# Start-up and input-mixer schedule: x loads issued from two queues, first weight piece converted on VectorE, statistics transpose and weight splits reordered across ACT, DVE and PE

A Trainium2 kernel in raw Bass, reviewed for correctness before it was run.

## The reference

~~~python
import jax, jax.numpy as jnp
from jax import lax
import numpy as np
D_MODEL = 1024
BATCH = 1
SEQ = 256
DEPTH = 2
N_A_LAYERS = DEPTH // 2
N_B_LAYERS = DEPTH - N_A_LAYERS
CONV_WIDTH = 3
D_FF = ((8 * D_MODEL // 3 + 127) // 128) * 128
HEAD_DIM = 128
N_HEADS = D_MODEL // HEAD_DIM
BLOCK_SIZE = 256
TOP_K_BLOCKS = 3
Q_CHUNK = 128
EPS = 1e-6
kernel_name = "yoco_shortconv_moba_convffn"
def rmsnorm(x, g):
    xf = x.astype(jnp.float32)
    y = xf * lax.rsqrt(jnp.mean(xf * xf, axis=-1, keepdims=True) + EPS)
    return (y * g.astype(jnp.float32)).astype(x.dtype)
def causal_dwconv(x, w):
    c = x.shape[-1]
    return lax.conv_general_dilated(
        x, w[:, None, :].astype(x.dtype), window_strides=(1,),
        padding=[(CONV_WIDTH - 1, 0)], dimension_numbers=("NWC", "WIO", "NWC"),
        feature_group_count=c)
def short_conv_mixer(h, w_in, w_conv, w_out):
    bg, cg, xv = jnp.split(h @ w_in, 3, axis=-1)
    return (bg * causal_dwconv(cg * xv, w_conv)) @ w_out
def conv_ffn(h, w_up, w_conv, b_conv, w_down):
    g, u = jnp.split(h @ w_up, 2, axis=-1)
    g = causal_dwconv(g, w_conv) + b_conv.astype(h.dtype)
    return (jax.nn.silu(g) * u) @ w_down
def alibi_slopes(n_heads):
    return jnp.asarray([2.0 ** (-8.0 * (i + 1) / n_heads) for i in range(n_heads)], dtype=jnp.float32)
def shared_kv(x, kv_norm, w_kv):
    b, s, _ = x.shape
    h = rmsnorm(x, kv_norm)
    k, v = jnp.split(h @ w_kv, 2, axis=-1)
    n_blocks = -(-s // BLOCK_SIZE)
    pad = n_blocks * BLOCK_SIZE - s
    def to_blocks(t):
        t = t.reshape(b, s, N_HEADS, HEAD_DIM).transpose(0, 2, 1, 3)
        t = jnp.pad(t, ((0, 0), (0, 0), (0, pad), (0, 0)))
        return t.reshape(b, N_HEADS, n_blocks, BLOCK_SIZE, HEAD_DIM)
    k_blocks, v_blocks = to_blocks(k), to_blocks(v)
    k_mean = jnp.mean(k_blocks.astype(jnp.float32), axis=3)
    return k_blocks, v_blocks, k_mean
def moba_attention(q, k_blocks, v_blocks, k_mean):
    b, h, s, dh = q.shape
    n_blocks = k_blocks.shape[2]
    n_chunks = s // Q_CHUNK
    k_eff = min(TOP_K_BLOCKS, n_blocks)
    scale = dh ** -0.5
    slopes = alibi_slopes(h)[None, :, None, None]
    bi = jnp.arange(b)[:, None, None, None]
    hi = jnp.arange(h)[None, :, None, None]
    offs = jnp.arange(BLOCK_SIZE, dtype=jnp.int32)
    kbs = k_eff * BLOCK_SIZE
    def chunk(c):
        start = c * Q_CHUNK
        q_c = lax.dynamic_slice_in_dim(q, start, Q_CHUNK, axis=2)
        pos_q = start + jnp.arange(Q_CHUNK, dtype=jnp.int32)
        own = start // BLOCK_SIZE
        gate = jnp.einsum("bhqd,bhnd->bhqn", q_c.astype(jnp.float32), k_mean)
        gate = jnp.where(jnp.arange(n_blocks) < own, gate, -jnp.inf)
        _, idx = lax.top_k(gate, k_eff)
        sel_valid = idx < own
        k_sel = k_blocks[bi, hi, idx]
        v_sel = v_blocks[bi, hi, idx]
        s_sel = jnp.einsum("bhqd,bhqjsd->bhqjs", q_c, k_sel).astype(jnp.float32) * scale
        dist_sel = (pos_q[None, None, :, None, None] - (idx[..., None] * BLOCK_SIZE + offs)).astype(jnp.float32)
        s_sel = jnp.where(sel_valid[..., None], s_sel - slopes[..., None] * dist_sel, -jnp.inf)
        k_own = lax.dynamic_index_in_dim(k_blocks, own, axis=2, keepdims=False)
        v_own = lax.dynamic_index_in_dim(v_blocks, own, axis=2, keepdims=False)
        s_own = jnp.einsum("bhqd,bhsd->bhqs", q_c, k_own).astype(jnp.float32) * scale
        dist_own = pos_q[:, None] - (own * BLOCK_SIZE + offs)[None, :]
        s_own = jnp.where(dist_own >= 0, s_own - slopes * dist_own.astype(jnp.float32), -jnp.inf)
        logits = jnp.concatenate([s_sel.reshape(b, h, Q_CHUNK, kbs), s_own], axis=-1)
        p = jax.nn.softmax(logits, axis=-1)
        p_sel = p[..., :kbs].reshape(b, h, Q_CHUNK, k_eff, BLOCK_SIZE).astype(q.dtype)
        p_own = p[..., kbs:].astype(q.dtype)
        return (jnp.einsum("bhqjs,bhqjsd->bhqd", p_sel, v_sel)
                + jnp.einsum("bhqs,bhsd->bhqd", p_own, v_own))
    outs = lax.map(chunk, jnp.arange(n_chunks, dtype=jnp.int32))
    return outs.transpose(1, 2, 0, 3, 4).reshape(b, h, s, dh)
def setup_inputs(seed: int = 0) -> dict:
    key = jax.random.key(seed)
    ks = jax.random.split(key, 16)
    D, F = D_MODEL, D_FF
    def nrm(k, shape, fan_in):
        return jax.random.normal(k, shape, jnp.float32) * (fan_in ** -0.5)
    def gain(k, shape):
        return 1.0 + 0.05 * jax.random.normal(k, shape, jnp.float32)
    return {
        "x": jax.random.normal(ks[0], (BATCH, SEQ, D), jnp.float32),
        "norm_mix": gain(ks[1], (DEPTH, D)),
        "norm_ffn": gain(ks[2], (DEPTH, D)),
        "ffn_w_up": nrm(ks[3], (DEPTH, D, 2 * F), D),
        "ffn_conv": nrm(ks[4], (DEPTH, CONV_WIDTH, F), CONV_WIDTH),
        "ffn_conv_b": 0.01 * jax.random.normal(ks[5], (DEPTH, F), jnp.float32),
        "ffn_w_down": nrm(ks[6], (DEPTH, F, D), F),
        "a_w_in": nrm(ks[7], (N_A_LAYERS, D, 3 * D), D),
        "a_conv": nrm(ks[8], (N_A_LAYERS, CONV_WIDTH, D), CONV_WIDTH),
        "a_w_out": nrm(ks[9], (N_A_LAYERS, D, D), D),
        "kv_norm": gain(ks[10], (D,)),
        "w_kv": nrm(ks[11], (D, 2 * D), D),
        "b_w_q": nrm(ks[12], (N_B_LAYERS, D, D), D),
        "b_w_o": nrm(ks[13], (N_B_LAYERS, D, D), D),
        "final_norm": gain(ks[14], (D,)),
    }
def reference(x, norm_mix, norm_ffn, ffn_w_up, ffn_conv, ffn_conv_b, ffn_w_down,
              a_w_in, a_conv, a_w_out, kv_norm, w_kv, b_w_q, b_w_o, final_norm):
    b, s, d = x.shape
    k_blocks = v_blocks = k_mean = None
    for i in range(DEPTH):
        h = rmsnorm(x, norm_mix[i])
        if i < N_A_LAYERS:
            x = x + short_conv_mixer(h, a_w_in[i], a_conv[i], a_w_out[i])
        else:
            j = i - N_A_LAYERS
            q = (h @ b_w_q[j]).reshape(b, s, N_HEADS, HEAD_DIM).transpose(0, 2, 1, 3)
            o = moba_attention(q, k_blocks, v_blocks, k_mean)
            x = x + o.transpose(0, 2, 1, 3).reshape(b, s, d) @ b_w_o[j]
        x = x + conv_ffn(rmsnorm(x, norm_ffn[i]), ffn_w_up[i], ffn_conv[i], ffn_conv_b[i], ffn_w_down[i])
        if i == N_A_LAYERS - 1:
            k_blocks, v_blocks, k_mean = shared_kv(x, kv_norm, w_kv)
    return rmsnorm(x, final_norm)
_drawn_inputs = setup_inputs
def setup_inputs(seed=0):
    import zlib
    import numpy as np
    out = dict(_drawn_inputs(seed))
    spreads = {}
    factors = {'ffn_conv_b': 8.0, 'kv_norm': 3.929}
    for name, (base, spread) in spreads.items():
        noise = np.random.default_rng([zlib.crc32(name.encode()), seed]).standard_normal(out[name].shape)
        drawn = base * np.exp(spread * noise) if base else spread * noise
        out[name] = __import__('jax').numpy.asarray(drawn.astype(out[name].dtype))
    for name, factor in factors.items():
        out[name] = (out[name] * factor).astype(out[name].dtype)
    return out
~~~

## The kernel before

This version passed the check below.

Parts that the change does not touch are left out, as marked.

~~~python
from contextlib import ExitStack
import concourse.bass as bass
from concourse import mybir
F32 = mybir.dt.float32
F32R = mybir.dt.float32r
ALU = mybir.AluOpType
ACT = mybir.ActivationFunctionType
AX_X = mybir.AxisListType.X
P = 128
EPS = 1e-6
RAW = 6
SPLIT = 3
MASKED = -1e30
def slot_order(D, F):
    units = F // 256
    order = []
    for i in range(D // 256):
        order += [("a_w_in", 0, D + 256 * i, False), ("a_w_in", 0, 2 * D + 256 * i, False)]
    order += [("a_w_in", 0, 256 * i, False) for i in range(D // 256)]
    order += [("a_w_out", 0, 256 * i, True) for i in range(D // 256)]
    def ffn(l):
        pieces = []
# ... lines 23 to 33 left out
def build(nc, x, x_columns, weights, params, norm_ffn, final_norm, out, F, TAPS):
    _, S, D = x.shape
    KD = D // P
    NH = D // P
    UNITS = F // (2 * P)
    FT = F // P
    COLS = KD * 256
    SCALE = float(P) ** -0.5
    SLOPE = [2.0 ** (-8.0 * (h + 1) / NH) for h in range(NH)]
    assert S == 2 * P and D == 1024 and UNITS * 2 * P == F and COLS == 2 * D and UNITS % 4 == 3
    A_IN, A_B, A_OUT = 0, KD, KD + KD // 2
    FFN = [A_OUT + KD // 2, 0]
# ... lines 46 to 49 left out
    SLOTS = FFN[1] + 3 * UNITS
    assert tuple(weights.shape) == (SLOTS, P, COLS)
    LOOPED = 4
    TURN = 3 * LOOPED
    TURNS = (UNITS - 3) // LOOPED
    assert TURN % RAW == 0 and TURN % SPLIT == 0
    AHEAD = [FFN[0] + 1, V0 + 1, FFN[1] + 1]
    SPARE = SPLIT
# ... lines 58 to 86 left out
    with ExitStack() as ctx:
        def sb(name, shape, dt=F32):
            return ctx.enter_context(nc.sbuf_tensor(name, shape, dt))
        def sem(name):
            return ctx.enter_context(nc.semaphore(name))
# ... lines 92 to 138 left out
        pair = [ctx.enter_context(nc.psum_tensor(f"pair{i}", [P, 2, 512], F32)) for i in range(2)]
        acc = [[ctx.enter_context(nc.psum_tensor(f"acc{t}{h}", [P, 512], F32)) for h in range(2)] for t in range(2)]
# ... lines 141 to 235 left out
        tail_scaled = sem("tail_scaled")
        def split_slot(s):
            return wgt[:, 0, place(s), :], wgt[:, 1, place(s), :]
        STAT = [0, 1, 2, 2, 3, 4]
        GAIN = {1: norm_ffn[0], 4: norm_ffn[1], 5: final_norm}
        HID = [hA, hA, hA, hB, hA]
        LAST = [A_OUT + KD // 2 - 1, FFN[0] + 3 * UNITS - 1, O0 + KD // 2 - 1, FFN[1] + 3 * UNITS - 1]
        GAINED = [1, 4, 5]
# ... lines 244 to 246 left out
            return hidden(n if n < 3 else n - 1, t, h)
        def by_feature(t, h):
            return normed[:, t, 512 * h:512 * h + 512].rearrange("p (k n) -> p k n", k=4)
        def step4(n, t, h):
            return 4 * n + 2 * t + h + 1
        def a_turn(i, b):
            return 2 * i + b + 1
        def f_turn(l, j, b):
            return 2 * (l * (UNITS - 1) + j - 1) + b + 1
        def head_bank(h):
            return pair[0][:, h % 2, :] if h >= NH - 2 else acc[h // 2 % 2][h % 2][:]
        TAIL = 640
        late = [pair[g][:, 0, 0:256] for g in range(2)]
        def split_kq(part, i):
            return part[:, i // 2 % 2, i % 2, :].rearrange("p (e n) -> p e n", e=2)
        block = ctx.enter_context(nc.Block())
        @block.sync
        def _(sp):
            def load(s):
                if s >= RAW:
                    sp.wait_ge(w_lo_ready, s - RAW + 1)
                if s == AHEAD[2] + RAW:
                    sp.wait_ge(ahead_rest, 1)
                sp.dma_start(raw[:, s % RAW, :], weights[s]).then_inc(landed[s % RAW], 16)
            def load_half(s, g, landing):
                part = slice(g * COLS // 2, (g + 1) * COLS // 2)
                sp.dma_start(raw[:, s, part], weights[s, :, part]).then_inc(landing, 16)
            def x_part(q):
                part = slice(KD + D // 2 * q if q else 0, KD + D // 2 * (q + 1))
                sp.dma_start(begin[:, part], x_columns[:, part]).then_inc(x_T_in[q], 16)
            def quarter(s, q):
                part = slice(q * COLS // 4, (q + 1) * COLS // 4)
                landing = landed[s] if q == 3 else (first_landed, second_landed)[s][q]
                sp.dma_start(raw[:, s, part], weights[s, :, part]).then_inc(landing, 16)
            def x_tile(t):
                sp.dma_start(xs[:, t, :], x_rows[:, t, :]).then_inc(x_in[t], 16)
            for q in range(2):
                x_part(q)
                quarter(0, q)
                quarter(1, q)
            for q in (2, 3):
                x_part(q)
                quarter(0, q)
            for q in (2, 3):
                quarter(1, q)
            load_half(2, 0, third_landed)
            x_tile(0)
            load_half(2, 1, landed[2])
            x_tile(1)
            sp.dma_start(par[:], params).then_inc(par_in, 16)
            load_half(3, 0, fourth_landed)
            load_half(3, 1, landed[3])
            for s in range(4, SLOTS):
                load(s)
            for h in range(2):
                sp.wait_ge(normed_ready, hidden(5, 0, h))
                sp.dma_start(out_rows[:, 0, 512 * h:512 * h + 512],
                             normed[:, 0, 512 * h:512 * h + 512]).then_inc(stored, 16)
            sp.wait_ge(tail_scaled, 1)
            sp.dma_start(out_rows[:, 1, 0:TAIL], normed[:, 1, 0:TAIL]).then_inc(stored, 16)
            sp.wait_ge(stored, 64)
        @block.gpsimd
        def _(pool):
# ... lines 310 to 343 left out
        def _(act):
            def hi(s, turn=None):
                act.wait_ge(landed[s % RAW], after(16 * (s // RAW + 1), turn, 16 * (TURN // RAW)))
                if s >= SPLIT:
                    act.wait_ge(slot_done, after(before(s) + 1, turn, TURN))
                act.activation(split_slot(s)[0], raw[:, s % RAW, :], ACT.Copy).then_inc(w_hi_ready, 2 if s + 1 in AHEAD else 1)
            def hi_ahead(o):
                s = AHEAD[o]
                act.wait_ge(landed[s % RAW], 16 * (s // RAW + 1))
                if o == 2:
                    act.wait_ge(slot_done, O0)
                act.activation(split_slot(s)[0], raw[:, s % RAW, :], ACT.Copy).then_inc(ahead_hi, 1)
            def square(z, t, h):
                part = xs[:, t, 512 * h:512 * h + 512]
# ... lines 358 to 364 left out
            def start_hi(k):
                act.wait_ge(x_T_in[k // 2], 16)
                act.activation(hA[:, 0, k, :], x_T0[:, k, :], ACT.Copy, scale=g_par[:, k:k + 1]).then_inc(start_hi_ready, 1)
            def h_hi(n, t, h):
                if n == 2:
# ... lines 370 to 374 left out
                part = by_feature(t, h) if n in (2, 3) else tr[h].rearrange("p (k n) -> p k n", k=4)
                act.activation(HID[n][:, 0, 4 * h:4 * h + 4, P * t:P * t + P], part, ACT.Copy).then_inc(h_hi_ready, 1)
            def load_gain(n):
                if n > 1:
# ... lines 379 to 396 left out
            def shared_boundary():
# ... lines 398 to 405 left out
                act.wait_ge(x_new, step4(1, 1, 1))
                act.activation(normed[:, 1, 512:], xs[:, 1, 512:], ACT.Copy, scale=rstd[:, 1:2]).then_inc(late_normed, 1)
                for h in range(2):
                    h_hi(2, 1, h)
            def copy_opening(s, t, o, r):
                if t:
                    act.wait_ge(slot_done, s + 2)
                else:
                    act.wait_ge(rows_done, r)
                act.activation(opening[:, t, :], by_rows[t], ACT.Copy).then_inc(opening_copied, 1)
            def tap_zero(l, j, gate, turn=None):
                g = glu[:, j % 2]
# ... lines 418 to 427 left out
            def acts(U, j, turn=None):
                act.wait_ge(act_full, after(U + 1, turn, LOOPED))
                act.activation(act_hi[:, j % 4], glu[:, j % 2], ACT.Copy).then_inc(act_hi_ready, 1)
            def unit(l, j, turn=None):
                s, U = gate_slot(l, j), l * UNITS + j
                if j >= 3:
                    hi(s + 2, turn)
                act.wait_ge(slot_done, after(s + 1, turn, TURN))
                if U:
                    act.wait_ge(conv_op, after(4 * U, turn, 4 * LOOPED))
                act.activation(whole[:, 0], cross[0], ACT.Copy).then_inc(f_cross, 1)
                hi(s + 3, turn)
                act.wait_ge(f_sum, after(f_turn(l, j, 0), turn, 2 * LOOPED))
                tap_zero(l, j, whole[:, 0], turn)
                silu(U, j, turn)
                act.wait_ge(slot_done, after(s + 2, turn, TURN))
                act.wait_ge(act_full, after(U, turn, LOOPED))
                act.activation(whole[:, 1], cross[1], ACT.Copy).then_inc(f_cross, 1)
                hi(s + 4, turn)
                acts(U, j, turn)
# ... lines 448 to 465 left out
            def exp(h):
                e = h % 2
                act.wait_ge(nbias_ready, h + 1)
                for t, cols in ((0, slice(0, 128)), (1, slice(128, 384))):
                    act.activation(logits[:, e, cols], logits[:, e, cols], ACT.Exp, bias=nbias[:, e, t:t + 1],
                                   scale=SCALE, accum_out=psums[:, e, t:t + 1]).then_inc(exp_ready, 1)
            def kq_copy(i):
                act.wait_ge(slot_done, KQ0 + i + 1)
                if i >= 2:
                    act.wait_ge(kq_lo_ready, i - 1)
                else:
                    act.wait_ge(h_lo_ready, hidden(3, 1, i))
                act.activation(whole[:, i % 2], cross[i % 2], ACT.Copy).then_inc(kq_cross, 1)
            def kq(i):
                act.wait_ge(kq_sum, i + 1)
                act.activation(kq_first[:, i // 2 % 2, i % 2], whole[:, i % 2, :, 0:P], ACT.Copy).then_inc(kq_full_ready, 1)
                tok = slice(P if i % 2 else 0, S)
                act.activation(split_kq(kq_hi, i)[:, :, tok], whole[:, i % 2, :, tok], ACT.Copy).then_inc(kq_hi_ready, 1)
            def v(q, t):
                if t:
                    act.wait_ge(slot_done, V0 + 2 * q + 2)
                else:
                    act.wait_ge(rows_done, 2 + q)
                dst = (v_hi, v_own)[t]
                act.activation(dst[:, 512 * q:512 * q + 512], by_rows[t], ACT.Copy).then_inc(v_hi_ready, 1)
            def first_pieces_hi():
                act.wait_ge(first_landed[0], 16)
                for k in range(2):
                    part = slice(256 * k, 256 * k + 256)
                    act.activation(split_slot(0)[0][:, part], raw[:, 0, part], ACT.Copy).then_inc(first_hi if k else first_piece, 1)
            def quarter_hi(s, q):
                act.wait_ge(landed[s] if q == 3 else (first_landed, second_landed)[s][q], 16)
                part = slice(q * COLS // 4, (q + 1) * COLS // 4)
                act.activation(split_slot(s)[0][:, part], raw[:, s, part],
                               ACT.Copy).then_inc(w_hi_ready if q == 3 else (first_hi, second_hi)[s], 1)
            def half_hi(s, g):
                act.wait_ge(landed[s] if g else (third_landed, fourth_landed)[s - 2], 16)
                part = slice(g * COLS // 2, (g + 1) * COLS // 2)
                act.activation(split_slot(s)[0][:, part], raw[:, s, part],
                               ACT.Copy).then_inc(w_hi_ready if g else (third_hi, fourth_hi)[s - 2], 1)
            act.wait_ge(warmed, 1)
            act.activation(mx[:, 0, :], warm_tile[:, 0:2], ACT.Copy).then_inc(table_loaded, 1)
            start_hi(0)
            start_hi(1)
            first_pieces_hi()
            quarter_hi(1, 0)
            start_hi(2)
            start_hi(3)
            for s in range(2):
                quarter_hi(s, 1)
            for q in (2, 3):
                start_hi(2 * q)
                start_hi(2 * q + 1)
                quarter_hi(0, q)
            for q in (2, 3):
                quarter_hi(1, q)
            def mixer_cross(i, b):
                if i < KD // 2:
                    act.wait_ge(slot_done, A_IN + 2 * i + b + 1)
                    if i:
                        act.wait_ge(*((a_conv_done, 2 * i) if b else (cx_ready, i)))
                else:
                    act.wait_ge(slot_done, A_B + 2 * (i - KD // 2) + b + 1)
                    k = 2 * (i - KD // 2) + b
                    act.wait_ge(*((gated, k - 1) if k >= 2 else (a_conv_done, KD) if k else (cx_ready, KD // 2)))
                act.activation(a_whole[:, b], cross[b], ACT.Copy).then_inc(a_cross, 1)
            mixer_cross(0, 0)
            half_hi(2, 0)
            square(0, 0, 0)
            square(0, 0, 1)
            half_hi(2, 1)
            mixer_cross(0, 1)
            square(0, 1, 0)
            square(0, 1, 1)
            half_hi(3, 0)
            half_hi(3, 1)
            act.wait_ge(inv_T, 1)
            act.activation(inv_all, acc[0][0][:, 0:S], ACT.Copy).then_inc(inv_all_ready, 1)
            hi(4)
            for i in range(1, KD // 2):
                mixer_cross(i, 0)
                hi(2 * i + 3)
                mixer_cross(i, 1)
                hi(2 * i + 4)
            def mixed(i):
                act.wait_ge(gated, i + 1)
                act.activation(mix_hi[:, 2 * i:2 * i + 2, :], conv_out[:, 2 * i:2 * i + 2, :],
                               ACT.Copy).then_inc(mix_hi_ready, 1)
            for k in range(KD // 2):
                mixer_cross(KD // 2 + k // 2, k % 2)
                if k < KD // 2 - 1:
                    hi(A_B + k + 3)
                mixed(k)
                if k == KD // 2 - 2:
# ... lines 560 to 585 left out
            def heads_probs(p):
                for e in range(2):
                    act.wait_ge(probs_T, 2 * p + e + 1)
                    bank = head_bank(2 * p + e)
                    act.activation(pt_own[:, e, :], bank[:, 256:384], ACT.Copy).then_inc(pt_own_ready, 1)
                    act.activation(pt_hi[:, e, :], bank[:, 0:256], ACT.Copy).then_inc(pt_hi_ready, 1)
            def heads_mixed(p):
                for e in range(2):
                    act.wait_ge(heads_out, 2 * p + e + 1)
                    act.activation(mix_hi[:, 2 * p + e, :], head_bank(2 * p + e)[:, 0:256], ACT.Copy).then_inc(mix_hi_ready, 1)
            for p in range(NH // 2 - 1):
                kq_copy(2 * p + 2)
# ... lines 598 to 617 left out
            def last_boundary():
                def scale_first(h):
                    cols = slice(512 * h, 512 * h + 512)
                    act.wait_ge(gained, step4(GAINED.index(5), 0, h))
                    act.activation(normed[:, 0, cols], normed[:, 0, cols], ACT.Copy, scale=rstd[:, 0:1]).then_inc(normed_ready, 1)
                for h in range(2):
                    square(4, 0, h)
# ... lines 625 to 632 left out
                scale_first(1)
                act.wait_ge(slot_done, LAST[3] + 1)
                square_late(1)
                act.wait_ge(rstd_ready, 10)
                act.wait_ge(gained, step4(GAINED.index(5), 1, 2))
                act.activation(normed[:, 1, TAIL:], normed[:, 1, TAIL:], ACT.Copy, scale=rstd[:, 1:2]).then_inc(tail_normed, 1)
                act.wait_ge(tail_normed, 1)
                act.dma_start(out_rows[:, 1, TAIL:], normed[:, 1, TAIL:]).then_inc(stored, 16)
            last_boundary()
        @block.vector
        def _(dve):
            def lo(s, turn=None):
                dve.wait_ge(w_hi_ready, after(s + 1, turn, TURN))
                whi, wlo = split_slot(s)
                dve.tensor_tensor(wlo, raw[:, s % RAW, :], whi.bitcast(F32),
                                  ALU.subtract).then_inc(w_lo_ready, 2 if s + 1 in AHEAD else 1)
            def lo_half(s, g):
                dve.wait_ge(w_hi_ready, s + 1)
                whi, wlo = [w[:, g * COLS // 2:(g + 1) * COLS // 2] for w in split_slot(s)]
                ins = dve.tensor_tensor(wlo, raw[:, s % RAW, g * COLS // 2:(g + 1) * COLS // 2], whi.bitcast(F32), ALU.subtract)
                if g:
                    ins.then_inc(w_lo_ready, 1)
            def lo_ahead(o):
                dve.wait_ge(ahead_hi, o + 1)
                cols = slice(0, COLS // 2 if o == 2 else COLS)
                whi, wlo = [w[:, cols] for w in split_slot(AHEAD[o])]
                dve.tensor_tensor(wlo, raw[:, AHEAD[o] % RAW, cols], whi.bitcast(F32), ALU.subtract).then_inc(ahead_lo, 1)
            def residual(r, t, h):
                dve.wait_ge(*((slot_done, LAST[r] + 1) if t and h else (acc_done, 3 * r + 2 * t + h + 1)))
                part = xs[:, t, 512 * h:512 * h + 512]
                if r:
# ... lines 664 to 775 left out
            def ffn(l):
# ... lines 777 to 789 left out
                if l == 0:
                    lo_ahead(1)
                    lo(V0)
            def a_whole_sum(i, b):
                dve.wait_ge(a_cross, a_turn(i, b))
                dve.tensor_tensor(a_whole[:, b], a_whole[:, b], main[b], ALU.add).then_inc(a_sum, 1)
            c_all, cx = a_whole[:, 0], a_whole[:, 1]
            def c_times_x(i):
                dve.wait_ge(a_sum, a_turn(i, 1))
                dve.wait_ge(c_scaled, i + 1)
                dve.tensor_tensor(cx, c_all, cx, ALU.mult).then_inc(cx_ready, 1)
            def conv_taps(i, halves=(0, 1)):
                dve.wait_ge(cx_ready, i + 1)
                for e in halves:
# ... lines 804 to 831 left out
            def v(q):
                dve.wait_ge(v_hi_ready, 2 * q + 1)
                cols = slice(512 * q, 512 * q + 512)
                dve.tensor_tensor(v_lo[:, cols], by_rows[0], v_hi[:, cols].bitcast(F32),
                                  ALU.subtract).then_inc(v_lo_ready, 1)
# ... lines 837 to 844 left out
                dve.wait_ge(max_ready, 2 * h + 2)
                dve.tensor_scalar(nbias[:, e, :], mx[:, e, :], -SCALE, None, ALU.mult).then_inc(nbias_ready, 1)
            def normal_probs(h):
                e = h % 2
                dve.wait_ge(exp_ready, 2 * h + 2)
                dve.reciprocal(rinv[:, e, :], psums[:, e, :]).then_inc(rinv_ready, 1)
                dve.wait_ge(rinv_ready, h + 1)
                for t, cols in ((0, slice(0, 128)), (1, slice(128, 384))):
                    dve.tensor_scalar(logits[:, e, cols], logits[:, e, cols], rinv[:, e, t:t + 1], None,
                                      ALU.mult).then_inc(probs_ready, 1)
            def start_lo(k):
                dve.wait_ge(start_hi_ready, k + 1)
                dve.scalar_tensor_tensor(out=hA[:, 1, k, :], in0=x_T0[:, k, :], scalar=g_par[:, k:k + 1],
                                         in1=hA[:, 0, k, :].bitcast(F32), op0=ALU.mult,
                                         op1=ALU.subtract).then_inc(start_lo_ready, 1)
            def quarter_lo(s, q):
                dve.wait_ge(*((w_hi_ready, s + 1) if q == 3 else ((first_hi, second_hi)[s], q + 1)))
                part = slice(q * COLS // 4, (q + 1) * COLS // 4)
                whi, wlo = [w[:, part] for w in split_slot(s)]
                dve.tensor_tensor(wlo, raw[:, s, part], whi.bitcast(F32),
                                  ALU.subtract).then_inc(w_lo_ready if q == 3 else (first_lo, second_lo)[s], 1)
            def half_lo(s, g):
                dve.wait_ge(*((w_hi_ready, s + 1) if g else ((third_hi, fourth_hi)[s - 2], 1)))
                part = slice(g * COLS // 2, (g + 1) * COLS // 2)
                whi, wlo = [w[:, part] for w in split_slot(s)]
                dve.tensor_tensor(wlo, raw[:, s, part], whi.bitcast(F32),
                                  ALU.subtract).then_inc(w_lo_ready if g else (third_lo, fourth_lo)[s - 2], 1)
            dve.memset(warm_tile[:], 1.0).then_inc(warmed, 1)
            for q in range(2):
                start_lo(2 * q)
                start_lo(2 * q + 1)
                quarter_lo(0, q)
                quarter_lo(1, q)
            for q in (2, 3):
                start_lo(2 * q)
                start_lo(2 * q + 1)
                quarter_lo(0, q)
            for q in (2, 3):
                quarter_lo(1, q)
            a_whole_sum(0, 0)
            half_lo(2, 0)
            mean_square(0, 0)
            half_lo(2, 1)
            a_whole_sum(0, 1)
            mean_square(0, 1)
            dve.wait_ge(ms_full, 2)
            dve.reciprocal(inv_ms[:], msq[:, :, 1]).then_inc(inv_ready, 1)
            half_lo(3, 0)
            half_lo(3, 1)
            c_times_x(0)
            dve.wait_ge(par_in, 16)
            conv_taps(0, (0,))
            for i in range(1, KD // 2):
                a_whole_sum(i, 0)
                conv_taps(i - 1, (1,))
                lo(2 * i + 2)
                lo(2 * i + 3)
                a_whole_sum(i, 1)
                c_times_x(i)
                conv_taps(i, (0,))
            conv_taps(KD // 2 - 1, (1,))
            lo(KD + 2)
            for k in range(KD // 2):
                gate_a(k)
                if k < KD // 2 - 1:
                    lo(A_B + k + 3)
                mixed(k)
                if k == KD // 2 - 2:
                    lo_ahead(0)
            lo(A_OUT + 2)
            lo(A_OUT + 3)
            lo(A_OUT + 4)
            boundary(0, 1)
            ffn(0)
# ... lines 919 to 921 left out
            v(0)
            lo(V0 + 3)
            feature_scale(3, 0)
            feature_scale(3, 1)
            lo(KQ0)
            v(1)
            h_lo(3, 0)
# ... lines 929 to 975 left out
            def last_boundary():
                def gain_late(g):
                    cols = slice(512 + 256 * g, 768 + 256 * g)
                    dve.tensor_tensor(normed[:, 1, cols], late[g], gain[:, cols], ALU.mult).then_inc(gained, 1)
                dve.wait_ge(slot_done, LAST[3] - 1)
                for g in range(2):
                    dve.tensor_tensor(late[g], xs[:, 1, 512 + 256 * g:768 + 256 * g], acc[1][1][:, 256 * g:256 * g + 256],
# ... lines 983 to 1006 left out
        def _(pe):
            def split_matmul(dst, parts, first, last):
                (sh, sl), (mh, ml) = parts
                pe.matmul(dst, sh, mh, start=first, stop=False)
                pe.matmul(dst, sh, ml, start=False, stop=False)
                return pe.matmul(dst, sl, mh, start=False, stop=last)
            def onto(dst, parts):
                (sh, sl), (mh, ml) = parts
                pe.matmul(dst, sh, mh, start=False, stop=False, skip_group_check=True)
                pe.matmul(dst, sh, ml, start=False, stop=False, skip_group_check=True)
                return pe.matmul(dst, sl, mh, start=False, stop=False, skip_group_check=True)
            def wait_slot(s, turn=None):
                if s in AHEAD:
                    pe.wait_ge(ahead_lo, AHEAD.index(s) + 1)
                    if s == AHEAD[2]:
                        pe.wait_ge(ahead_rest, 1)
                    return
                pe.wait_ge(w_lo_ready, after(s + 1, turn, TURN))
            def project(s, b, hid, halves, turn=None):
                whi, wlo = split_slot(s)
                def both(e, first):
                    for k in range(KD):
                        w = slice(256 * k + P * e, 256 * k + P * e + P)
                        last = pe.matmul(pair[b][:, e, :].rearrange("p (a n) -> p a n", a=2), whi[:, w], hid[:, :, k, :],
                                         start=first and k == 0, stop=not first and k == KD - 1, skip_group_check=not first)
                    return last
                def narrow(e, first):
                    for k in range(KD):
                        w = slice(256 * k + P * e, 256 * k + P * e + P)
                        last = pe.matmul(pair[b][:, e, 0:S], wlo[:, w], hid[:, 0, k, :],
                                         start=first and k == 0, stop=k == KD - 1)
                    return last
                for turn_of, run in enumerate((narrow, both) if b else (both, narrow)):
                    if run is narrow:
                        wait_slot(s, turn)
                    for e in halves:
                        last = run(e, turn_of == 0)
                return last
            def part_both(s, b, ks):
                whi = split_slot(s)[0]
                for e in range(2):
                    for k in ks:
                        w = slice(256 * k + P * e, 256 * k + P * e + P)
                        pe.matmul(pair[b][:, e, :].rearrange("p (a n) -> p a n", a=2), whi[:, w], hA[:, :, k, :],
                                  start=k == 0, stop=False)
            def part_narrow(s, b, ks):
                wlo = split_slot(s)[1]
                for e in range(2):
                    for k in ks:
                        w = slice(256 * k + P * e, 256 * k + P * e + P)
                        last = pe.matmul(pair[b][:, e, 0:S], wlo[:, w], hA[:, 0, k, :], start=False, stop=k == KD - 1)
                return last
            def rows_of_two(s, t, n=None, late=None):
                tok = slice(P * t, P * t + P)
                a, b = sorted((place(s), place(s + 1)))
                dst = by_rows[t].rearrange("p (s n) -> p s n", s=2)
# ... lines 1063 to 1076 left out
                return last
            def accumulate(s, left, t, e, first=False, closes=None):
                ah, al = [part[:, P * t:P * t + P] for part in left[e]]
                wh, wl = [[w[:, D * e + 512 * h:D * e + 512 * h + 512] for h in range(2)] for w in split_slot(s)]
# ... lines 1081 to 1103 left out
            def finish_last(sA, leftA, ready_A, leftB, ready_B):
# ... lines 1105 to 1116 left out
                for g in range(2):
                    for s, left in ((sA, leftA), (sB, leftB)):
                        whi, wlo = split_slot(s)
                        for e in range(2):
                            act_parts = [part[:, P:2 * P] for part in left[e]]
                            w = slice(D * e + 512 + 256 * g, D * e + 768 + 256 * g)
                            last = onto(late[g], (act_parts, (whi[:, w], wlo[:, w])))
                    last.then_inc(*((slot_done, 2) if g else (tail_done, 1)))
            def finish(sA, leftA, ready_A, leftB, ready_B, n):
                sB = sA + 1
# ... lines 1127 to 1134 left out
                for e in range(2):
                    last = accumulate(sA, leftA, 1, e)
                last.then_inc(slot_done, 1)
                accumulate_half(sB, leftB, 1, 0).then_inc(acc_done, 1)
                transposes(n, 0)
                accumulate_half(sB, leftB, 1, 1).then_inc(slot_done, 1)
            def open_two(s, n):
                wait_slot(s)
                wait_slot(s + 1)
                rows_of_two(s, 0, n, lambda: transposes(n, 1)).then_inc(rows_done, 1)
                rows_of_two(s, 1, n).then_inc(slot_done, 2)
            def turn_opening(o, t):
                pe.wait_ge(opening_copied, 2 * o + t + 1)
# ... lines 1148 to 1153 left out
            def two_after_opening(s, o):
# ... lines 1155 to 1157 left out
                turn_opening(o, 1)
                project(s, 0, hA, (1,)).then_inc(slot_done, 1)
                wide_slot(s + 1, 1, hA)
            def wide_slot(s, b, hid, turn=None):
                if b:
                    wait_slot(s, turn)
                else:
                    pe.wait_ge(w_hi_ready, after(s + 1, turn, TURN))
                project(s, b, hid, (0, 1), None if b else turn).then_inc(slot_done, 1)
            def deep_slot(s, left, first=False, turn=None, closes=None):
                wait_slot(s, turn)
                for t in range(2):
                    for e in range(2):
                        last = accumulate(s, left, t, e, first=(first and e == 0), closes=closes if t and e else None)
                last.then_inc(slot_done, 1)
            def mix_pair(i):
                return [(mix_hi[:, 2 * i + e, :], mix_lo[:, 2 * i + e, :]) for e in range(2)]
# ... lines 1175 to 1181 left out
            def down(l, j, turn=None):
                U = l * UNITS + j - 2
                pe.wait_ge(act_lo_ready, after(U + 1, turn, LOOPED))
                deep_slot(gate_slot(l, j) + 2, act_pair(j - 2), first=(j == 2), turn=turn, closes=1 if l and j == UNITS - 1 else None)
            def ffn(l, n):
# ... lines 1187 to 1195 left out
                U = l * UNITS + j
# ... lines 1197 to 1206 left out
            def quarter(s, q):
                for k in (2 * q, 2 * q + 1):
                    if s == q == k == 0:
                        pe.wait_ge(first_piece, 1)
                    else:
                        pe.wait_ge(*((w_hi_ready, s + 1) if q == 3 else ((first_hi, second_hi)[s], q + 1)))
                    pe.wait_ge(start_lo_ready, k + 1)
                    part_both(s, s, (k,))
                pe.wait_ge(*((w_lo_ready, s + 1) if q == 3 else ((first_lo, second_lo)[s], q + 1)))
                return part_narrow(s, s, (2 * q, 2 * q + 1))
            def half_both(s, g):
                pe.wait_ge(*((w_hi_ready, s + 1) if g else ((third_hi, fourth_hi)[s - 2], 1)))
                part_both(s, s - 2, range(4 * g, 4 * g + 4))
            def half_narrow(s, g):
                pe.wait_ge(*((w_lo_ready, s + 1) if g else ((third_lo, fourth_lo)[s - 2], 1)))
                return part_narrow(s, s - 2, range(4 * g, 4 * g + 4))
            for q in range(2):
                quarter(0, q)
                quarter(1, q)
            quarter(0, 2)
            quarter(0, 3).then_inc(slot_done, 1)
            quarter(1, 2)
            quarter(1, 3).then_inc(slot_done, 1)
            pe.wait_ge(a_sum, a_turn(0, 0))
            half_both(2, 0)
            half_both(2, 1)
            half_narrow(2, 0)
            pe.wait_ge(consts, 1)
            pe.wait_ge(inv_ready, 1)
            for t in range(2):
                last = pe.transpose(acc[0][0][:, P * t:P * t + P], inv_ms[:, t:t + 1].to_broadcast([P, P]), ident[:])
            last.then_inc(inv_T, 1)
            half_narrow(2, 1).then_inc(slot_done, 1)
            pe.wait_ge(a_sum, a_turn(0, 1))
            half_both(3, 0)
            half_both(3, 1)
            half_narrow(3, 0)
            half_narrow(3, 1).then_inc(slot_done, 1)
            for i in range(2, KD // 2):
                for b in range(2):
                    pe.wait_ge(a_sum, a_turn(i - 1, b))
                    wide_slot(A_IN + 2 * i + b, b, hA)
            for k in range(KD // 2):
                pe.wait_ge(a_sum, a_turn(KD // 2 - 1 + k // 2, k % 2))
                wide_slot(A_B + k, k % 2, hA)
            for i in range(KD // 2 - 2):
                pe.wait_ge(mix_lo_ready, i + 1)
                deep_slot(A_OUT + i, mix_pair(i), first=(i == 0))
            i = KD // 2 - 2
            finish(A_OUT + i, mix_pair(i), (mix_lo_ready, i + 1), mix_pair(i + 1), (mix_lo_ready, i + 2), 1)
            ffn(0, 1)
            open_two(V0, 2)
            wait_slot(V0 + 2)
            wait_slot(V0 + 3)
            pe.wait_ge(v_lo_ready, 1)
            rows_of_two(V0 + 2, 0).then_inc(rows_done, 1)
            pe.wait_ge(v_hi_ready, 2)
            rows_of_two(V0 + 2, 1).then_inc(slot_done, 2)
            wait_slot(KQ0)
            pe.wait_ge(v_lo_ready, 2)
            project(KQ0, 0, hA, (0, 1)).then_inc(slot_done, 1)
            pe.wait_ge(v_hi_ready, 4)
            pe.wait_ge(h_lo_ready, hidden(3, 1, 1))
            wide_slot(KQ0 + 1, 1, hB)
            def scores(h):
                e, par = h % 2, h // 2 % 2
# ... lines 1273 to 1276 left out
                K = (kq_hi[:, par, 0, 256 * e:256 * e + 256], kq_lo[:, par, 0, 256 * e:256 * e + 256])
                Q = (kq_hi[:, par, 1, 256 * e:256 * e + 256], kq_lo[:, par, 1, 256 * e:256 * e + 256])
# ... lines 1279 to 1286 left out
            def weigh(h):
# ... lines 1288 to 1291 left out
                pe.matmul(dst[:, P:256], v_own[:, head], pt_own[:, e, :],
                          start=False, stop=True).then_inc(heads_out, 1)
            pe.wait_ge(squared, step4(2, 1, 1))
            for p in range(NH // 2 - 1):
                sK, sQ = KQ0 + 2 * p + 2, KQ0 + 2 * p + 3
                wait_slot(sK)
                pe.wait_ge(kq_sum, 2 * p + 1)
                project(sK, 0, hA, (0, 1)).then_inc(slot_done, 1)
                if p:
                    weigh(2 * p - 2)
# ... lines 1302 to 1322 left out
            pe.wait_ge(mix_lo_ready, KD // 2 + 6)
            out_rows_of(0, 0).then_inc(slot_done, 1)
            transpose_probs(2 * p)
            transpose_probs(2 * p + 1)
            out_rows_of(1, 0).then_inc(slot_done, 1)
            weigh(2 * p)
            weigh(2 * p + 1)
            finish(O0 + 2, mix_pair(2), (mix_lo_ready, KD // 2 + 6), mix_pair(3), (mix_lo_ready, KD // 2 + 8), 4)
            ffn(1, 4)
def kernel(**inputs):
# ... lines 1333 to 1336 left out
    D, F, TAPS = named["x"].shape[2], named["ffn_conv"].shape[2], named["a_conv"].shape[1]
# ... lines 1338 to 1357 left out
    for name in arrays:
        a = arrays[name] = np.ascontiguousarray(arrays[name])
        args.append(nc.dram_tensor(name, a.shape, mybir.dt.from_np(a.dtype), kind="ExternalInput").ap())
    args.append(nc.dram_tensor("out", arrays["in_x"].shape, F32, kind="ExternalOutput").ap())
# ... lines 1362 to 1364 left out
~~~

## The change

The change shortens the start of the kernel. The first two column parts of x are loaded from the ACT queue while SP loads weights, and the rounding of the first 256 weight columns moves from ScalarE to VectorE so that both engines work on slot 0 at once. The inverse-mean-square transposes and their evacuation move earlier. In the mixer's projections of slots 4 to 7 the PE starts both slots of a pair with the high half, so that VectorE may produce the low halves later.

~~~diff
--- before.py
+++ after.py
@@ -258,8 +258,11 @@
         TAIL = 640
         late = [pair[g][:, 0, 0:256] for g in range(2)]
         def split_kq(part, i):
             return part[:, i // 2 % 2, i % 2, :].rearrange("p (e n) -> p e n", e=2)
+        def x_part(engine, q):
+            part = slice(KD + D // 2 * q if q else 0, KD + D // 2 * (q + 1))
+            engine.dma_start(begin[:, part], x_columns[:, part]).then_inc(x_T_in[q], 16)
         block = ctx.enter_context(nc.Block())
         @block.sync
         def _(sp):
             def load(s):
@@ -270,23 +273,19 @@
                 sp.dma_start(raw[:, s % RAW, :], weights[s]).then_inc(landed[s % RAW], 16)
             def load_half(s, g, landing):
                 part = slice(g * COLS // 2, (g + 1) * COLS // 2)
                 sp.dma_start(raw[:, s, part], weights[s, :, part]).then_inc(landing, 16)
-            def x_part(q):
-                part = slice(KD + D // 2 * q if q else 0, KD + D // 2 * (q + 1))
-                sp.dma_start(begin[:, part], x_columns[:, part]).then_inc(x_T_in[q], 16)
             def quarter(s, q):
                 part = slice(q * COLS // 4, (q + 1) * COLS // 4)
                 landing = landed[s] if q == 3 else (first_landed, second_landed)[s][q]
                 sp.dma_start(raw[:, s, part], weights[s, :, part]).then_inc(landing, 16)
             def x_tile(t):
                 sp.dma_start(xs[:, t, :], x_rows[:, t, :]).then_inc(x_in[t], 16)
             for q in range(2):
-                x_part(q)
                 quarter(0, q)
                 quarter(1, q)
             for q in (2, 3):
-                x_part(q)
+                x_part(sp, q)
                 quarter(0, q)
             for q in (2, 3):
                 quarter(1, q)
             load_half(2, 0, third_landed)
@@ -487,13 +486,12 @@
                 else:
                     act.wait_ge(rows_done, 2 + q)
                 dst = (v_hi, v_own)[t]
                 act.activation(dst[:, 512 * q:512 * q + 512], by_rows[t], ACT.Copy).then_inc(v_hi_ready, 1)
-            def first_pieces_hi():
+            def second_piece_hi():
                 act.wait_ge(first_landed[0], 16)
-                for k in range(2):
-                    part = slice(256 * k, 256 * k + 256)
-                    act.activation(split_slot(0)[0][:, part], raw[:, 0, part], ACT.Copy).then_inc(first_hi if k else first_piece, 1)
+                part = slice(256, 512)
+                act.activation(split_slot(0)[0][:, part], raw[:, 0, part], ACT.Copy).then_inc(first_hi, 1)
             def quarter_hi(s, q):
                 act.wait_ge(landed[s] if q == 3 else (first_landed, second_landed)[s][q], 16)
                 part = slice(q * COLS // 4, (q + 1) * COLS // 4)
                 act.activation(split_slot(s)[0][:, part], raw[:, s, part],
@@ -502,13 +500,15 @@
                 act.wait_ge(landed[s] if g else (third_landed, fourth_landed)[s - 2], 16)
                 part = slice(g * COLS // 2, (g + 1) * COLS // 2)
                 act.activation(split_slot(s)[0][:, part], raw[:, s, part],
                                ACT.Copy).then_inc(w_hi_ready if g else (third_hi, fourth_hi)[s - 2], 1)
+            for q in range(2):
+                x_part(act, q)
             act.wait_ge(warmed, 1)
             act.activation(mx[:, 0, :], warm_tile[:, 0:2], ACT.Copy).then_inc(table_loaded, 1)
             start_hi(0)
             start_hi(1)
-            first_pieces_hi()
+            second_piece_hi()
             quarter_hi(1, 0)
             start_hi(2)
             start_hi(3)
             for s in range(2):
@@ -537,11 +537,11 @@
             mixer_cross(0, 1)
             square(0, 1, 0)
             square(0, 1, 1)
             half_hi(3, 0)
-            half_hi(3, 1)
             act.wait_ge(inv_T, 1)
             act.activation(inv_all, acc[0][0][:, 0:S], ACT.Copy).then_inc(inv_all_ready, 1)
+            half_hi(3, 1)
             hi(4)
             for i in range(1, KD // 2):
                 mixer_cross(i, 0)
                 hi(2 * i + 3)
@@ -856,8 +856,11 @@
                 dve.wait_ge(start_hi_ready, k + 1)
                 dve.scalar_tensor_tensor(out=hA[:, 1, k, :], in0=x_T0[:, k, :], scalar=g_par[:, k:k + 1],
                                          in1=hA[:, 0, k, :].bitcast(F32), op0=ALU.mult,
                                          op1=ALU.subtract).then_inc(start_lo_ready, 1)
+            def first_piece_hi():
+                dve.wait_ge(first_landed[0], 16)
+                dve.tensor_copy(split_slot(0)[0][:, 0:256], raw[:, 0, 0:256]).then_inc(first_piece, 1)
             def quarter_lo(s, q):
                 dve.wait_ge(*((w_hi_ready, s + 1) if q == 3 else ((first_hi, second_hi)[s], q + 1)))
                 part = slice(q * COLS // 4, (q + 1) * COLS // 4)
                 whi, wlo = [w[:, part] for w in split_slot(s)]
@@ -869,8 +872,9 @@
                 whi, wlo = [w[:, part] for w in split_slot(s)]
                 dve.tensor_tensor(wlo, raw[:, s, part], whi.bitcast(F32),
                                   ALU.subtract).then_inc(w_lo_ready if g else (third_lo, fourth_lo)[s - 2], 1)
             dve.memset(warm_tile[:], 1.0).then_inc(warmed, 1)
+            first_piece_hi()
             for q in range(2):
                 start_lo(2 * q)
                 start_lo(2 * q + 1)
                 quarter_lo(0, q)
@@ -895,12 +899,12 @@
             dve.wait_ge(par_in, 16)
             conv_taps(0, (0,))
             for i in range(1, KD // 2):
                 a_whole_sum(i, 0)
+                lo(2 * i + 2)
                 conv_taps(i - 1, (1,))
-                lo(2 * i + 2)
+                a_whole_sum(i, 1)
                 lo(2 * i + 3)
-                a_whole_sum(i, 1)
                 c_times_x(i)
                 conv_taps(i, (0,))
             conv_taps(KD // 2 - 1, (1,))
             lo(KD + 2)
@@ -1021,9 +1025,9 @@
                     if s == AHEAD[2]:
                         pe.wait_ge(ahead_rest, 1)
                     return
                 pe.wait_ge(w_lo_ready, after(s + 1, turn, TURN))
-            def project(s, b, hid, halves, turn=None):
+            def project(s, b, hid, halves, turn=None, narrow_first=None):
                 whi, wlo = split_slot(s)
                 def both(e, first):
                     for k in range(KD):
                         w = slice(256 * k + P * e, 256 * k + P * e + P)
@@ -1035,9 +1039,9 @@
                         w = slice(256 * k + P * e, 256 * k + P * e + P)
                         last = pe.matmul(pair[b][:, e, 0:S], wlo[:, w], hid[:, 0, k, :],
                                          start=first and k == 0, stop=k == KD - 1)
                     return last
-                for turn_of, run in enumerate((narrow, both) if b else (both, narrow)):
+                for turn_of, run in enumerate((narrow, both) if (b if narrow_first is None else narrow_first) else (both, narrow)):
                     if run is narrow:
                         wait_slot(s, turn)
                     for e in halves:
                         last = run(e, turn_of == 0)
@@ -1229,24 +1233,26 @@
             quarter(1, 3).then_inc(slot_done, 1)
             pe.wait_ge(a_sum, a_turn(0, 0))
             half_both(2, 0)
             half_both(2, 1)
-            half_narrow(2, 0)
             pe.wait_ge(consts, 1)
             pe.wait_ge(inv_ready, 1)
             for t in range(2):
                 last = pe.transpose(acc[0][0][:, P * t:P * t + P], inv_ms[:, t:t + 1].to_broadcast([P, P]), ident[:])
             last.then_inc(inv_T, 1)
+            half_narrow(2, 0)
             half_narrow(2, 1).then_inc(slot_done, 1)
             pe.wait_ge(a_sum, a_turn(0, 1))
             half_both(3, 0)
             half_both(3, 1)
             half_narrow(3, 0)
             half_narrow(3, 1).then_inc(slot_done, 1)
             for i in range(2, KD // 2):
                 for b in range(2):
+                    s = A_IN + 2 * i + b
                     pe.wait_ge(a_sum, a_turn(i - 1, b))
-                    wide_slot(A_IN + 2 * i + b, b, hA)
+                    pe.wait_ge(w_hi_ready, s + 1)
+                    project(s, b, hA, (0, 1), narrow_first=False).then_inc(slot_done, 1)
             for k in range(KD // 2):
                 pe.wait_ge(a_sum, a_turn(KD // 2 - 1 + k // 2, k % 2))
                 wide_slot(A_B + k, k % 2, hA)
             for i in range(KD // 2 - 2):
~~~

## The check

The check is the build for the chip, then a run in the instruction-level simulator with its race detector on. The run must end, and the outputs must be finite and agree with the reference within bounds. The ways it can end:

A. it passes
B. a data race: two accesses to the same memory (SBUF, PSUM or DRAM) that nothing orders, a PSUM bank conflict among them
C. a semaphore race: a wait that different increments can meet, or an increment or clear that is not ordered with a wait and can change what the wait sees
D. deadlock or hang: instructions wait on each other for ever, whether the build finds the cycle, the simulator stops, or the run times out
E. NaN or inf turns up in an output or on the way
F. wrong values: finite, but they differ from the reference by more than the check allows
G. a read of memory that was never written or still holds another tile's data, or an access out of bounds
H. the build refuses the kernel: no space, an operand or instruction that the hardware rules do not allow, or a check of the builder such as low-precision accumulation
I. the chip stops the program with an error

## The review, before the run

**x loads.** `x_part(act, 0)` and `x_part(act, 1)` now run on the ACT queue, and parts 2 and 3 stay on SP. Each part has its own `x_T_in[q]` and a disjoint slice of `begin`. `start_hi` waits `x_T_in[k // 2]`, and `start_lo` waits `start_hi_ready`. Safe.

**Statistics move.**
- PE now waits `inv_ready` before `half_narrow(2, 0)`. DVE reaches that reciprocal after `half_lo(2, *)`, `a_whole_sum(0, 1)` and the mean squares.
- Those need only slots 0 and 1 done and ACT work up to `square(0, 1, 1)`.
- ACT waits `inv_T` before `half_hi(3, 1)`. DVE needs that half only in `half_lo(3, 1)`, after the reciprocal. No cycle.
- `w_hi_ready` still counts slots in order, because `half_hi(3, 1)` precedes `hi(4)`.
- The transposes write `acc[0][0]`, a different bank from the open group in `pair[0]`.

**DVE mixer loop.**
- `a_whole_sum(i, 1)` needs slot 2i+1 finished. Its low half is `lo(2(i-1)+3)` from the previous trip, or `half_lo(3, 1)` when i = 1.
- `lo(2i+2)` needs `hi(2i+2)`, which ACT issues before `mixer_cross(i, 0)`. `lo(2i+3)` needs `hi(2i+3)`, which ACT issues before `mixer_cross(i, 1)`.
- `conv_taps(i - 1, (1,))` still precedes the sum that rewrites `a_whole[:, 1]`. ACT's copy into that buffer waits `a_conv_done, 2 * i`. Safe.

**PE order.**
- With `narrow_first=False`, slots 5 and 7 run `both` and then `narrow`. The first `both` matmul has start set, and the last `narrow` has stop set, as slots 4 and 6 already did.
- The high half is guarded by `w_hi_ready, s + 1` and the low half by `wait_slot(s)`.
- Reuse of `pair[b]` is guarded by `a_sum`. Safe.

**First weight piece (least trust).**
- DVE now writes `split_slot(0)[0][:, 0:256]` with `dve.tensor_copy(...).then_inc(first_piece, 1)`. ACT writes columns 256:512 and raises `first_hi` to 1.
- PE is covered: it waits `first_piece, 1` for k = 0 and `first_hi, 1` for k = 1.
- The later overwrite of that place by `half_hi(3, 0)` follows PE through `slot_done`.
- The dtype looks fine, since DVE already writes the rounded low parts into the same tensor.

The other reader is `quarter_lo(0, 0)` on DVE. It subtracts `whi.bitcast(F32)` over columns 0:512, and its only wait is `first_hi >= 1`. In the old version ACT wrote both pieces in order, so that one increment covered all 512 columns. Now it covers only 256:512.

Columns 0:256 come from an earlier DVE instruction, and DVE never waits `first_piece`. No indirect path exists either:
- `second_piece_hi` waits only `first_landed[0]`.
- `start_hi` waits only `x_T_in`.
- `warmed` is raised before the copy.
- PE, the only waiter on `first_piece`, signals nothing that DVE awaits before this subtraction.

Program order is therefore all that joins the write to the read. Elsewhere this kernel does not rely on program order for a DVE read after a DVE write. `normal_probs` waits `rinv_ready` right after its own reciprocal, `c_times_x` waits `a_sum`, `conv_taps` waits `cx_ready`, and the reciprocal waits `ms_full`.

The Trainium skill's VectorE page says the pipeline drain does not make a same-engine read-after-write safe without a semaphore. It also reports that one intervening DVE op removed the stale read on silicon. Two `start_lo` calls stand between here, so the values would probably be right. A detector that follows semaphores would still find the pair unordered. The missing line is `dve.wait_ge(first_piece, 1)` before that subtraction.

The remaining doubt is whether the detector accepts same-engine order when other instructions intervene.

Chances: A 24%, B 66%, C 2%, D 3%, E 1%, F 2%, G 1%, H 1%, I 0%.

Forecast: B

## The result

The version failed with a data race.

~~~text
RaceCondition: Single-core race (core 0)
READ(wgt) without proper synchronization with prior op WRITE(wgt) which is DVE instruction #2, but this READ is only synchronized with DVE instructions through #1.
Prior Instruction I-1348 : DVE TensorCopy wait:S[first_landed0]>=16 out=[dt.float32r@wgt_set:[[16384, 128], [1, 256]]] in=[dt.float32@raw_set:[[12288, 128], [1, 256]]]  update:S[first_piece]++1
Current Instruction I-1354 : DVE TensorTensor wait:S[first_hi]>=1 out=[dt.float32r@wgt_set+8192:[[16384, 128], [1, 512]]] in=[dt.float32@raw_set:[[12288, 128], [1, 512]], dt.float32@wgt_set:[[16384, 128], [1, 512]]] op=AluOpType.subtract  update:S[first_lo]++1
~~~

## The repair

A later version passed the same check. Against the failing version:

~~~diff
--- before.py
+++ after.py
@@ -856,18 +856,20 @@
                 dve.wait_ge(start_hi_ready, k + 1)
                 dve.scalar_tensor_tensor(out=hA[:, 1, k, :], in0=x_T0[:, k, :], scalar=g_par[:, k:k + 1],
                                          in1=hA[:, 0, k, :].bitcast(F32), op0=ALU.mult,
                                          op1=ALU.subtract).then_inc(start_lo_ready, 1)
             def first_piece_hi():
                 dve.wait_ge(first_landed[0], 16)
                 dve.tensor_copy(split_slot(0)[0][:, 0:256], raw[:, 0, 0:256]).then_inc(first_piece, 1)
             def quarter_lo(s, q):
                 dve.wait_ge(*((w_hi_ready, s + 1) if q == 3 else ((first_hi, second_hi)[s], q + 1)))
+                if s == q == 0:
+                    dve.wait_ge(first_piece, 1)
                 part = slice(q * COLS // 4, (q + 1) * COLS // 4)
                 whi, wlo = [w[:, part] for w in split_slot(s)]
                 dve.tensor_tensor(wlo, raw[:, s, part], whi.bitcast(F32),
                                   ALU.subtract).then_inc(w_lo_ready if q == 3 else (first_lo, second_lo)[s], 1)
             def half_lo(s, g):
                 dve.wait_ge(*((w_hi_ready, s + 1) if g else ((third_hi, fourth_hi)[s - 2], 1)))
                 part = slice(g * COLS // 2, (g + 1) * COLS // 2)
                 whi, wlo = [w[:, part] for w in split_slot(s)]
                 dve.tensor_tensor(wlo, raw[:, s, part], whi.bitcast(F32),
~~~

## Why

**The fault.** The change splits the rounding of slot 0's first 512 weight columns between two engines. VectorE writes columns 0:256 in `first_piece_hi`, through `dve.tensor_copy(...).then_inc(first_piece, 1)`. ScalarE writes columns 256:512 in `second_piece_hi` and raises `first_hi` to 1.

The reader of all 512 columns is `quarter_lo(0, 0)` on VectorE. Its subtraction takes `whi.bitcast(F32)` as an input, and its only wait resolves to `first_hi >= 1`. That wait was not changed.

Before the change, ScalarE wrote both pieces in its own order, and the second piece raised `first_hi`. One wait therefore covered both. That version passed, so the checker accepted the later ScalarE increment as covering the earlier ScalarE write. Once the first piece moved to another engine, `first_hi` said nothing about it.

**How the message arises.** VectorE's stream starts with `dve.memset(warm_tile[:], 1.0).then_inc(warmed, 1)`, which is instruction #1. `first_piece_hi()` follows, and its `TensorCopy` is instruction #2.

ScalarE executes `act.wait_ge(warmed, 1)` before its activations. When it later raises `first_hi`, that increment carries the knowledge that VectorE's memset has finished, and no later VectorE instruction. The two `start_lo` calls in between wait on `start_hi_ready`, which is also raised by ScalarE after `warmed` and adds nothing.

Hence the report: the read "is only synchronized with DVE instructions through #1", while the write "is DVE instruction #2". The printed operands agree. The `TensorCopy` writes `[1, 256]` at the start of `wgt_set`. The `TensorTensor` reads `[1, 512]` from the same start and waits only `S[first_hi]>=1`.

**The repair.** Two lines are added in `quarter_lo`:

`if s == q == 0:`
`    dve.wait_ge(first_piece, 1)`

The copy itself raises `first_piece`, so the wait holds the subtraction until the copy has completed. This is a real ordering edge from the write to the read, so it cures the fault and does not merely silence the check. It cannot block, because the copy precedes the wait on the same engine and needs only `first_landed[0]`. PE's own `pe.wait_ge(first_piece, 1)` is unaffected, since a wait consumes nothing.

The condition limits the wait to the one quarter with a VectorE writer. Every other quarter's high part is still written by ScalarE in `quarter_hi`.

**What is unrelated.** The repair leaves the rest of the change as it was and passes. The x loads on the ACT queue, the earlier transposes, the later `half_hi(3, 1)`, the reordered mixer loop and `narrow_first=False` are therefore not involved.

**What is not settled.** The run stopped at the race, so it does not show whether the failing version would have produced right values.

## On a chip

The Trainium skill's VectorE page says a same-engine read after write is not made safe by the pipeline drain, but it also reports that one intervening DVE op removed the stale read on trn2. Two `start_lo` instructions stand between the copy and the subtraction here, so harm on a chip is unlikely but not excluded by any stated guarantee; no chip run is shown.

## The review in hindsight

The review named the right letter, the right pair of instructions and the line that the repair later added. The deciding step was to list every reader of columns 0:256 and not stop at PE, whose new producer was already covered by `first_piece`. It then asked what `first_hi >= 1` still proves: "Now it covers only 256:512."

It also closed the indirect paths, noting that "`warmed` is raised before the copy". That is the fact behind the tool's "through #1".

Its remaining doubt was whether the detector accepts same-engine order when other instructions intervene. The result settles that for this case: two `start_lo` calls in between did not satisfy it. The examples it cited from the kernel, such as `normal_probs` waiting `rinv_ready` directly after its own reciprocal, could not settle that by themselves, because a wait that is present does not show what the detector would say without it.

## What to carry to other kernels

When part of a buffer's production moves to another engine, list every reader of the whole range and ask again what each reader's existing semaphore proves. An increment that covered two writes from one engine covers only its own part once the other write leaves, unless the engine that raises it has first waited for that other write. If the new producer is the reader's own engine, program order is not enough: on VectorE the reader still needs a wait that cannot be met before the producer completes, such as one on the producer's own semaphore, or an explicit drain between the two, and here instructions in between did not satisfy the race detector.
